# A change to a kernel

A Trainium2 kernel in raw Bass for eight cores. Each change is traced through the code before it is run; then its result is given, and at the end why.

## The inputs

From the reference program:

~~~python
D_MODEL = 2048
BATCH = 4
SEQ = 2048
DEPTH = 1
MEM_LEN = 256
HEAD_DIM = 128
POOL_WINDOWS = (2, 4, 8, 16)
POOL_WIDTH = D_MODEL // 4
POOL_GROUP = POOL_WIDTH // len(POOL_WINDOWS)
ATTN_WIDTH = D_MODEL - POOL_WIDTH
DILATED_PAIRS = ((128, 1), (512, 4), (2048, 16))
ATTN_HEADS = ATTN_WIDTH // HEAD_DIM
HEADS_PER_GROUP = ATTN_HEADS // len(DILATED_PAIRS)
ATTN_OUT_WIDTH = HEADS_PER_GROUP * HEAD_DIM
IN_PROJ_WIDTH = POOL_WIDTH + 3 * ATTN_WIDTH
MIX_OUT_WIDTH = POOL_WIDTH + ATTN_OUT_WIDTH
CROSS_HEADS = 4
CROSS_HEAD_DIM = D_MODEL // CROSS_HEADS
D_FF = 11 * D_MODEL // 4
ROPE_THETA = 10000.0
EPS = 1e-6
BAND_BLOCK = 64
NEG = -1e30
def setup_inputs(seed: int = 0) -> dict:
    key = jax.random.key(seed)
    ks = jax.random.split(key, 24)
    def w(k, shape, fan_in):
        return jax.random.normal(k, shape, jnp.float32) * (fan_in ** -0.5)
    def gain(k, shape):
        return 1.0 + 0.05 * jax.random.normal(k, shape, jnp.float32)
    x = jax.random.normal(ks[0], (BATCH, SEQ, D_MODEL), jnp.float32)
    mem = jax.random.normal(ks[1], (BATCH, MEM_LEN, D_MODEL), jnp.float32)
    offs = jax.random.randint(ks[2], (BATCH, 1), 0, 1024, dtype=jnp.int32)
    positions = (jnp.arange(SEQ, dtype=jnp.int32)[None, :] + offs).astype(jnp.int32)
    L = DEPTH
    return {
        "x": x,
        "mem": mem,
        "positions": positions,
        "ffn1_norm": gain(ks[3], (L, D_MODEL)),
        "ffn1_w_gate": w(ks[4], (L, D_MODEL, D_FF), D_MODEL),
        "ffn1_w_up": w(ks[5], (L, D_MODEL, D_FF), D_MODEL),
        "ffn1_w_down": w(ks[6], (L, D_FF, D_MODEL), D_FF),
        "mix_norm": gain(ks[7], (L, D_MODEL)),
        "w_in": w(ks[8], (L, D_MODEL, IN_PROJ_WIDTH), D_MODEL),
        "pool_w": w(ks[9], (L, len(POOL_WINDOWS), POOL_GROUP, POOL_GROUP), POOL_GROUP),
        "pool_scale": gain(ks[10], (L, POOL_WIDTH)),
        "w_out": w(ks[11], (L, MIX_OUT_WIDTH, D_MODEL), MIX_OUT_WIDTH),
        "cross_norm": gain(ks[12], (L, D_MODEL)),
        "mem_norm": gain(ks[13], (L, D_MODEL)),
        "w_cq": w(ks[14], (L, D_MODEL, D_MODEL), D_MODEL),
        "w_ck": w(ks[15], (L, D_MODEL, D_MODEL), D_MODEL),
        "w_cv": w(ks[16], (L, D_MODEL, D_MODEL), D_MODEL),
        "w_co": w(ks[17], (L, D_MODEL, D_MODEL), D_MODEL),
        "ffn2_norm": gain(ks[18], (L, D_MODEL)),
        "ffn2_w_gate": w(ks[19], (L, D_MODEL, D_FF), D_MODEL),
        "ffn2_w_up": w(ks[20], (L, D_MODEL, D_FF), D_MODEL),
        "ffn2_w_down": w(ks[21], (L, D_FF, D_MODEL), D_FF),
        "final_norm": gain(ks[22], (D_MODEL,)),
    }
~~~

## The kernel

This version passes the check below. Parts that the changes do not touch are left out, as marked.

~~~python
import numpy as np
import concourse.bass as bass
import concourse.mybir as mybir
from concourse.bass_utils import run_bass_kernel_spmd
F32 = mybir.dt.float32
BF16 = mybir.dt.bfloat16
I32 = mybir.dt.int32
AF = mybir.ActivationFunctionType
ALU = mybir.AluOpType
AX = mybir.AxisListType
D = 2048
NT = 1024
KC = 16
NF = 44
DFF = 5632
G = 11
# ... lines 17 to 31 left out
    def up(self, key, by=1):
        self.n += by
        self.table[key] = self.n
        return by
    def also(self, key):
        self.table[key] = self.n
    def at(self, key):
        return self.table.get(key, 1)
# ... lines 40 to 43 left out
    def wait_ge(self, count, value):
        if value > self.seen.get(count.name, 0):
            self.seen[count.name] = value
            self.e.wait_ge(count.h, value)
def ffn_order(gi):
    fs = list(range(gi * G, gi * G + G))
    if gi == 0:
        for hf in range(2):
# ... lines 52 to 55 left out
    for f in fs:
        for part in ('gate', 'up'):
            for hf in range(2):
                yield (part, f, hf)
def down_order(p, gi):
# ... lines 61 to 93 stand in the diff
    for t in range(tiles):
        steps.append(('score', j, g, t))
# ... lines 96 to 122 left out
    for part, f, hf in ffn_order(gi):
# ... lines 124 to 141 left out
        for hf in range(2):
            yield ('cw', oc, hf)
def program(nc, table):
    def din(name, shape, dt=F32):
        return nc.dram_tensor(name, list(shape), dt, kind="ExternalInput").ap()
    xT_own = din("xT_own", [D, NT])
    xT_oth = din("xT_oth", [D, NT])
    memT = din("memT", [D, 256])
    pos_own = din("pos_own", [128, NT], I32)
    pos_oth = din("pos_oth", [128, NT], I32)
    cst = din("cst", [128, 64])
# ... lines 153 to 159 stand in the diff
    w2gu = din("w2gu", [2 * NF, 128, KC * 128])
    w2d = din("w2d", [NG, KC, 128, G * 128])
# ... lines 162 to 169 left out
    outT = nc.dram_tensor("outT", [D, NT], F32, kind="ExternalOutput").ap()
    scr_k = nc.dram_tensor("scr_k", [12, 128, NT], BF16).ap()
    scr_a = nc.dram_tensor("scr_a", [2, 128, KC, 512], BF16).ap()
    scr_b = nc.dram_tensor("scr_b", [KC, 128, 8, 128], BF16).ap()
    scr_v = nc.dram_tensor("scr_v", [12, 128, 16, 128], BF16).ap()
    top = [SBUF0]
    def sb(name, shape, dt):
        size = {F32: 4, I32: 4, BF16: 2}[dt]
        for n in shape[1:]:
            size *= n
        at = top[0]
        top[0] = at + (size + 31) // 32 * 32
        assert top[0] <= 229344, name
        return nc.alloc_sbuf_tensor_at(name, list(shape), dt, offset=at)
    HB = sb("HB", [128, KC, NT], F32)
    XN = sb("XN", [128, KC, NT], BF16)
    WFM = [sb("wfm%d" % i, [128, KC, 128], BF16) for i in range(NWFM)]
    CST = sb("CST", [128, 64], F32)
# ... lines 188 to 199 stand in the diff
    COS2 = sb("COS2", [128, NT], F32)
    SIN2 = sb("SIN2", [128, NT], F32)
    shared = top[0]
    ACTB = [sb("actb%d" % i, [128, NT], BF16) for i in range(G)]
# ... lines 204 to 206 left out
    COS = sb("cos1", [128, NT], F32)
    SIN = sb("sin1", [128, NT], F32)
    angles_at = top[0]
    MN = sb("mn", [128, KC, 256], BF16)
    top[0] = made
    RSM = sb("rsm", [128, 256], F32)
    KVH = sb("kvh", [128, 4, 256], BF16)
# ... lines 214 to 220 left out
    OQF = [sb("qfo%d" % i, [128, 512], F32) for i in range(2)]
    OT1 = sb("t1o", [128, 512], F32)
    OT2 = sb("t2o", [128, 512], F32)
    KST = [sb("kst%d" % i, [128, NT], BF16) for i in range(2)]
    OVT = [sb("vts%d" % i, [128, NT], BF16) for i in range(2)]
    VST = [sb("vst%d" % i, [128, 16, 128], BF16) for i in range(2)]
    MF = [sb("mf%d" % i, [128, 4, 256], F32) for i in range(4)]
    SQM = [sb("sqm%d" % i, [128, 256], F32) for i in range(2)]
    ACM = sb("acm", [128, 256], F32)
# ... lines 230 to 233 left out
    QF = [sb("qfw%d" % i, [128, 512], F32) for i in range(2)]
    T1, T2 = SQG[0], SQG[1]
    QG = sb("qg", [128, 3, NT], BF16)
    KG = sb("kg", [128, 3, 2 * NT], BF16)
    VG = sb("vg", [128, 3, 16, 128], BF16)
# ... lines 239 to 245 left out
    UP = sb("up", [128, NT + 16], F32)
    A1 = sb("a1", [128, NT + 16], F32)
# ... lines 248 to 254 left out
    AQK = [sb("aqk%d" % i, [128, KC, 512], BF16) for i in range(2)]
    PX = [sb("px%d" % i, [128, 512], F32) for i in range(2)]
    PN = [sb("pn%d" % i, [128, 512], BF16) for i in range(2)]
# ... lines 258 to 261 left out
    PS = [nc.alloc_psum_tensor("ps%d" % i, [128, 512], F32) for i in range(8)]
    PSB = PS[7][:].bitcast(BF16)
    PSB3 = PSB.rearrange("p (t d) -> p t d", d=128)
    PSC3 = [PS[b][:].bitcast(BF16).rearrange("p (t d) -> p t d", d=128) for b in (6, 7)]
    pe_done = Count(nc, "pe_done", table)
    act_done = Count(nc, "act_done", table)
    dve_done = Count(nc, "dve_done", table)
    const_in = Count(nc, "const_in", table)
    x_in = [[Count(nc, "x_in%d_%d" % (c, hf), table) for hf in range(2)] for c in range(KC)]
    xo_in = [[Count(nc, "xo_in%d_%d" % (c, hf), table) for hf in range(2)] for c in range(KC // 2)]
# ... lines 272 to 274 left out
    mem_in = [Count(nc, "mem_in%d" % i, table) for i in range(4)]
# ... lines 276 to 280 left out
    ko_in = [Count(nc, "ko_in%d" % i, table) for i in range(3)]
    vo_in = [Count(nc, "vo_in%d" % i, table) for i in range(3)]
    k_out = [Count(nc, "k_out%d" % i, table) for i in range(2)]
    v_out = [Count(nc, "v_out%d" % i, table) for i in range(2)]
    out_out = Count(nc, "out_out", table)
    pe, act, dve, pool, sp = (Engine(e) for e in (nc.tensor, nc.scalar, nc.vector, nc.gpsimd, nc.sync))
    bank_of = table.setdefault('bank_of', {})
    emptied = table.setdefault('emptied', {})
    SCL = 128 ** -0.5
    SCC = 512 ** -0.5
    def hs(hf):
        return slice(hf * 512, (hf + 1) * 512)
    def tile_ap(buf2d, g, t):
        if g == 0:
            return buf2d[:, t * 128:(t + 1) * 128]
        if g == 1:
            r, lb = t // 2, t % 2
            return buf2d[:, 512 * lb + r:512 * lb + 512:4]
# ... lines 299 to 317 stand in the diff
            for t in range(8 if g < 2 else 2):
                att_index[j, g, t] = len(att_index)
    staged = {}
    for kind, hh, u in MEMORY:
        if kind in ('cq', 'co'):
            staged[kind, hh, u] = len(staged)
    norms = ['f1o', 'mixo', 'f1w', 'mixw', 'crs', 'f2', 'fin']
    RS = {name: RSS[i % 2] for i, name in enumerate(norms)}
    before = {name: norms[i - 1] for i, name in enumerate(norms) if i}
    gain_col = {'f1o': 0, 'mixo': 1, 'f1w': 0, 'mixw': 1, 'crs': 2, 'mem': 3, 'f2': 4, 'fin': 5}
    rope_keys = []
    for st in oth_order():
# ... lines 330 to 332 left out
    for st in mixer_order():
        if st[0] in 'qk':
            rope_keys.append(st)
    rope_index = {k: i for i, k in enumerate(rope_keys)}
# ... lines 337 to 344 stand in the diff
            before = tenant.get(b)
            tenant[b] = key
            bank_of[key] = b
            if before in emptied:
                which, value = emptied[before]
                pe.wait_ge(act_done if which == 'act' else dve_done, value)
            return PS[b]
        def next_bank(key, ring):
            b = rings[ring][turn[ring] % len(rings[ring])]
            turn[ring] += 1
            return open_bank(key, b)
        def weights():
            m = loads[0]
            loads[0] += 1
            s = m % NWFM
            pe.wait_ge(w_in[s], 16 * (m // NWFM + 1))
            return WFM[s]
        def used():
            pe_done.also(('wfm', loads[0] - 1))
# ... lines 364 to 374 left out
        def project(key, ring, wt, nk, rhs, w=512):
            ps = next_bank(key, ring)
            for k in range(nk):
                ins = nc.tensor.matmul(ps[:, 0:w], wt[:, k, :], rhs(k), start=k == 0, stop=k == nk - 1)
            ins.then_inc(pe_done.h, pe_done.up(key))
        def stat(name, hf, ring):
            ps = next_bank(('st', name, hf), ring)
            pe.wait_ge(dve_done, dve_done.at(('acc', name, hf)))
            nc.tensor.matmul(ps[:], ONF[:], ACC[:, hs(hf)], start=True, stop=True).then_inc(
                pe_done.h, pe_done.up(('st', name, hf)))
# ... lines 385 to 393 left out
        def memory(kind, hh, u):
# ... lines 395 to 407 left out
            else:
                flat = wt[:].rearrange("p k c -> p (k c)")
                for mt in range(2):
                    ps = next_bank((kind, hh, u, mt), 'F')
                    pe.wait_ge(dve_done, dve_done.at(('cv', hh, 3)))
                    for cc in range(4):
                        ins = nc.tensor.matmul(ps[:], KVH[:, cc, mt * 128:(mt + 1) * 128],
                                               flat[:, cc * 512:(cc + 1) * 512], start=cc == 0, stop=cc == 3)
# ... lines 416 to 429 stand in the diff
        def ffn(p, name):
# ... lines 431 to 467 left out
        def transposes(key, src, g, rows):
            open_bank(key, 7)
            for n, t in enumerate(rows):
                out = PSB[:, n * 128:(n + 1) * 128] if g < 2 else PSB[0:64, n * 128:(n + 1) * 128]
                ins = nc.tensor.transpose(out, tile_ap(src, g, t), IDB[:])
            ins.then_inc(pe_done.h, pe_done.up(key))
# ... lines 474 to 477 left out
        for st in oth_order():
            if st[0] in 'vk':
# ... lines 480 to 513 stand in the diff
            if st[0] in 'qkv':
                kind, j, g, hf = st
                if hf == 0:
                    wt = weights()
# ... lines 518 to 581 left out
        for st in cross_order():
# ... lines 583 to 612 left out
        for hf in range(2):
            stat('fin', hf, 'F')
    def scalar_program():
# ... lines 616 to 630 left out
        def gained(name, c, hf):
            col = gain_col[name] * KC + c
            nc.scalar.activation(out=XN[:, c, hs(hf)], in_=HB[:, c, hs(hf)], func=AF.Copy,
                                 scale=GN[:, col:col + 1]).then_inc(act_done.h, act_done.up(('xn', name, hf, c)))
# ... lines 635 to 686 left out
        ffn(0, 'f1o', 'mixo')
# ... lines 688 to 708 stand in the diff
            elif st[0] == 'k':
                hd, hf = st[1:]
                i = rope_index['ko', hd, hf]
# ... lines 712 to 722 stand in the diff
                sq('f1w', hf * KC + c, c, hf)
        end('oth')
        begin('oth')
# ... lines 726 to 731 stand in the diff
        emptied['st', 'mem', 0] = ('act', act_done.n)
        ffn(1, 'f1w', 'mixw')
        for hf in range(2):
            root('mixw', hf)
        for st in mixer_order():
            if st[0] in 'qk':
                kind, j, g, hf = st
# ... lines 739 to 747 left out
            elif st[0] == 'vt':
# ... lines 749 to 751 left out
                for rb in range(1 if g < 2 else 2):
                    act.wait_ge(pe_done, pe_done.at(('vt', j, g, rb)))
                    rows = slice(0, 128) if g < 2 else slice(0, 64)
                    nc.scalar.copy(out=VG[rows, g, rb * 8:(rb + 1) * 8, :], in_=PSB3[rows]).then_inc(
                        act_done.h, act_done.up(('vtc', j, g)))
                    emptied['vt', j, g, rb] = ('act', act_done.n)
# ... lines 758 to 764 stand in the diff
                nc.scalar.activation(out=PEX[i % 2][:, 0:w], in_=PS[bank_of[st]][:, 0:w], func=AF.Exp,
# ... lines 766 to 794 left out
        for st in cross_order():
# ... lines 796 to 823 left out
        for hf in range(2):
            root('fin', hf)
    def vector_program():
        V = nc.vector
        def own():
            dve.wait_ge(dve_done, dve_done.n)
# ... lines 830 to 834 left out
        def gained(name, c, hf):
            col = gain_col[name] * KC + c
            V.tensor_scalar(out=XN[:, c, hs(hf)], in0=HB[:, c, hs(hf)], scalar1=GN[:, col:col + 1], scalar2=None,
                            op0=ALU.mult).then_inc(dve_done.h, dve_done.up(('xn', name, hf, c)))
# ... lines 839 to 913 left out
        def angles():
            for n in range(4):
                tag, sl = 'ow'[n // 2], hs(n % 2)
                S, C = ((SIN, COS), (SIN2, COS2))[n // 2]
# ... lines 918 to 961 left out
        def scale_tables(name, S, C):
            for T in (C, S):
# ... lines 964 to 977 stand in the diff
            dve.wait_ge(act_done, act_done.at(('px', i)))
# ... lines 979 to 999 left out
        ffn(0, 'f1o', 'mixo')
# ... lines 1001 to 1050 stand in the diff
        ffn(1, 'f1w', 'mixw')
        inverse('mixw')
# ... lines 1053 to 1055 left out
        for st in mixer_order():
            if st[0] == 'v':
# ... lines 1058 to 1061 left out
                V.tensor_tensor(out=VTS[:, hs(hf)], in0=PS[bank_of[st]][:], in1=RS['mixw'][:, hs(hf)],
                                op=ALU.mult).then_inc(dve_done.h, dve_done.up(st))
                emptied[st] = ('dve', dve_done.n)
            elif st[0] == 'swap':
                kind, j, g, hf = st[1:]
                i = rope_index[st[1:]] % 2
                if j:
# ... lines 1069 to 1075 stand in the diff
                keys, vals, mcol, qw = score_tile(g, t)
                w = len(keys) * qw
# ... lines 1078 to 1109 left out
            elif st[0] == 'merge':
# ... lines 1111 to 1114 left out
                V.tensor_tensor(out=CCA[:, j, :], in0=NUM[:], in1=DEN[:], op=ALU.mult).then_inc(
# ... lines 1116 to 1118 left out
        W_ = NT + 16
        for g in range(4):
# ... lines 1121 to 1136 stand in the diff
                V.tensor_tensor(out=B4[:, 2:W_ - 1], in0=A1[:, 1:W_ - 2], in1=A1[:, 3:W_], op=ALU.add).then_inc(
                    dve_done.h, dve_done.up('sum4'))
                cur = B4
                own()
            if g >= 2:
                V.tensor_tensor(out=A1[:, 4:W_ - 3], in0=B4[:, 2:W_ - 5], in1=B4[:, 6:W_ - 1], op=ALU.add).then_inc(
                    dve_done.h, dve_done.up('sum8'))
                cur = A1
                own()
            if g >= 3:
                V.tensor_tensor(out=B4[:, 8:W_ - 7], in0=A1[:, 4:W_ - 11], in1=A1[:, 12:W_ - 3], op=ALU.add).then_inc(
# ... lines 1148 to 1157 stand in the diff
                dve_done.h, dve_done.up(('pl', g)))
        order = down_order(1, 0)
        for n, (oc, hf) in enumerate(order):
            dve.wait_ge(pe_done, pe_done.at(('wo', oc, hf)))
            V.tensor_tensor(out=HB[:, oc, hs(hf)], in0=PS[bank_of['wo', oc, hf]][:], in1=HB[:, oc, hs(hf)],
                            op=ALU.add).then_inc(dve_done.h, dve_done.up(('h', 'wo', oc, hf)))
# ... lines 1164 to 1171 left out
        V.reciprocal(out=RSC[:], in_=RSC[:]).then_inc(dve_done.h, dve_done.up('rsc'))
        own()
        V.tensor_scalar(out=RSC[:], in0=RSC[:], scalar1=SCC, scalar2=None, op0=ALU.mult).then_inc(
            dve_done.h, dve_done.up('rsc'))
        order = f2_order
        n = 0
        for st in cross_order():
# ... lines 1179 to 1205 left out
        for hf in range(2):
# ... lines 1207 to 1215 left out
    def weights_program():
        loads = [0]
        downs = [0]
        def load(src, nk):
            m = loads[0]
            loads[0] += 1
# ... lines 1222 to 1230 stand in the diff
            m = downs[0]
            downs[0] += 1
# ... lines 1233 to 1237 left out
        def ffn(p, Wgu, Wd, stage):
            for gi in range(NG):
                order = [oc for oc, hf in down_order(p, gi) if hf == 0 or (p == 2 and gi == NG - 1)]
                seen = []
                for part, f, hf in ffn_steps(p, gi):
# ... lines 1243 to 1260 left out
                    if p == 0 and gi == 0 and len(seen) == 20:
                        nc.gpsimd.dma_start(out=MSK[:], in_=masks).then_inc(mask_in.h, mask_in.up(0, 16))
                        nc.gpsimd.dma_start(out=IDB[:], in_=ident_in).then_inc(mask_in.h, mask_in.up(1, 16))
                for oc in order[NWD:]:
                    load_down(Wd, gi, oc)
        ffn(0, w1gu, w1d, None)
# ... lines 1267 to 1273 stand in the diff
            if st[0] in 'qkv' and st[3] == 0:
                load(win2[(st[1] * 3 + st[2]) * 3 + 'qkv'.index(st[0])], KC)
# ... lines 1276 to 1285 left out
        for st in cross_order():
# ... lines 1287 to 1293 left out
    def moves_program():
# ... lines 1295 to 1297 left out
        for hf in range(2):
# ... lines 1299 to 1301 left out
        for n, (dst, src) in enumerate([(CST, cst), (EDGE, edge), (PSC, pscale)]):
# ... lines 1303 to 1309 left out
        for n, (c, hf) in enumerate(down_order(0, NG - 1)):
# ... lines 1311 to 1315 left out
        sp.wait_ge(act_done, act_done.at(('end', ('ffn', 0))))
        sp.wait_ge(dve_done, dve_done.at(('end', ('ffn', 0))))
        for i in range(4):
            nc.sync.dma_start(out=MF[i][:], in_=memT.rearrange("(c p) t -> p c t", p=128)[:, 4 * i:4 * i + 4, :]).then_inc(
                mem_in[i].h, mem_in[i].up('mem', 16))
# ... lines 1321 to 1338 stand in the diff
        for (kind, hh, u), i in staged.items():
            sp.wait_ge(act_done, act_done.at(('staged', i)))
# ... lines 1341 to 1350 left out
        sp.wait_ge(act_done, act_done.at(('end', ('ffn', 1))))
        sp.wait_ge(dve_done, dve_done.at(('end', ('ffn', 1))))
        for st in mixer_order():
            if st[0] == 'k' and st[3] == 1:
                kind, j, g, hf = st
# ... lines 1356 to 1369 stand in the diff
                        vo_in[g].h, vo_in[g].up(j, 16))
        for i in range(2):
            sp.wait_ge(st_out[i], st_out[i].at(30 + i))
        sp.wait_ge(pe_done, pe_done.at(('pw', 3, 1)))
        for hp in range(2):
            nc.sync.dma_start(out=AQK[hp][:], in_=scr_a[hp]).then_inc(a_in[hp].h, a_in[hp].up('a', 16))
        ov = outT.rearrange("(c p) t -> p c t", p=128)
        for hf in range(2):
# ... lines 1378 to 1395 left out
def _fm(W, nk):
    K, C = W.shape
# ... lines 1398 to 1400 left out
def kernel(x, mem, positions, ffn1_norm, ffn1_w_gate, ffn1_w_up, ffn1_w_down, mix_norm, w_in, pool_w, pool_scale,
# ... lines 1402 to 1405 left out
    mem = np.asarray(mem, f32)
    positions = np.asarray(positions, np.int32)
# ... lines 1408 to 1410 left out
        return np.ascontiguousarray(np.stack([a, b], axis=1).reshape(2 * NF, 128, KC * 128))
# ... lines 1412 to 1420 left out
    for hd in range(12):
# ... lines 1422 to 1441 left out
    gains = np.ascontiguousarray(np.concatenate(
        [pc(ffn1_norm[0]), pc(mix_norm[0]), pc(cross_norm[0]), pc(mem_norm[0]), pc(ffn2_norm[0]), pc(final_norm)],
        axis=1))
    pscale = np.ascontiguousarray(np.asarray(pool_scale, f32)[0].reshape(4, 128).T)
    ident = np.eye(128, dtype=f32)
    ii = np.arange(128)[:, None]
    jj = np.arange(128)[None, :]
# ... lines 1449 to 1495 stand in the diff
            "poolw": poolw, "wout": woutf, "wcqt": wcqt, "wck": wckf, "wcv": wcvf, "wcom": wcom,
# ... lines 1497 to 1500 left out
    res = run_bass_kernel_spmd(nc, in_maps, core_ids=list(range(8)))
# ... lines 1502 to 1506 stand in the diff
~~~

## The check

Each version is built for the chip and then run in the instruction-level simulator with its race detector on. The run must end, and the outputs must be finite and agree with the reference within bounds. A version can fail by a data race, a semaphore race, a deadlock, NaN or inf, wrong values, a read of memory that it has not written, or a refusal by the build. The simulator fills memory that was never written with NaN and refuses most reads of bytes that still belong to an earlier tile.

## Change 1, to the kernel above

~~~diff
--- before.py
+++ after.py
@@ -61,33 +61,42 @@
     if p == 2 and gi == NG - 1:
         return [(oc, hf) for hf in range(2) for oc in range(KC)]
     return [(oc, hf) for oc in range(KC) for hf in range(2)]
+OTH_WIDTH = {0: 128, 1: 512, 2: NT}
+OTH_HEADS = [4 * g + j for j in range(4) for g in (2, 0, 1)]
+def oth_pieces(hd):
+    w = OTH_WIDTH[hd // 4]
+    return [(hf, min(w, 512)) for hf in range((w + 511) // 512)]
 def oth_order():
-    late, stats = [], []
-    for hd in range(12):
-        for hf in range(2):
-            yield ('v', hd, hf)
-            yield from late[:1]
-            late = late[1:]
-            yield from stats[:1]
-            stats = stats[1:]
-        late.append(('vt', hd))
-        if hd == 5:
-            stats = [('stat', c, hf) for hf in range(2) for c in range(KC)]
-        if hd == 6:
-            yield ('tables',)
-    for hd in range(12):
-        for hf in range(2):
-            yield ('k', hd, hf)
-            yield from late[:2]
-            late = late[2:]
-            yield from stats[:1]
-            stats = stats[1:]
-            late.append(('swap', hd, hf))
-    yield from late
+    late = []
+    stats = [('stat', c, hf) for hf in range(2) for c in range(KC)]
+    mems = [('mem', c) for c in range(KC)]
+    age = 0
+    for kind in 'vk':
+        for n, hd in enumerate(OTH_HEADS):
+            for hf, w in oth_pieces(hd):
+                yield (kind, hd, hf)
+                age += 1
+                while late and late[0][0] + 2 <= age:
+                    yield late.pop(0)[1]
+                if kind == 'k':
+                    late.append((age, ('swap', hd, hf)))
+                    many = 1 + (n % 3 == 0)
+                else:
+                    many = n >= 6
+                    for _ in range(2 if n >= 3 else 0):
+                        if mems:
+                            yield mems.pop(0)
+                for _ in range(many):
+                    if stats:
+                        yield stats.pop(0)
+            if kind == 'v':
+                late.append((age, ('vt', hd)))
+                if n % 3 == 1:
+                    yield ('halo', n // 3)
+    for _, st in late:
+        yield st
     yield from stats
-    for g in range(4):
-        for hf in range(2):
-            yield ('halo', g, hf)
+    yield ('memstat',)
 def att_steps(j, g):
     tiles = 8 if g < 2 else 2
     steps = []
@@ -153,7 +162,7 @@
     edge = din("edge", [128, 64])
     gains = din("gains", [128, 6 * KC])
     pscale = din("pscale", [128, 4])
-    masks = din("masks", [128, 1664])
+    masks = din("masks", [128, 896])
     ident_in = din("ident", [128, 128])
     w1gu = din("w1gu", [2 * NF, 128, KC * 128])
     w1d = din("w1d", [NG, KC, 128, G * 128])
@@ -188,12 +197,12 @@
     EDGE = sb("EDGE", [128, 64], F32)
     GN = sb("GN", [128, 6 * KC], F32)
     PSC = sb("PSC", [128, 4], F32)
-    MSK = sb("MSK", [128, 1664], BF16)
+    MSK = sb("MSK", [128, 896], BF16)
     IDB = sb("IDB", [128, 128], BF16)
     ONF = sb("ONF", [128, 128], F32)
     ONB = sb("ONB", [128, 128], BF16)
     EPSB = sb("EPSB", [128, 1], F32)
-    UPH = sb("UPH", [128, 4, 16], F32)
+    UPH = sb("UPH", [128, 4, 8], F32)
     SQG = [sb("sqg%d" % i, [128, 512], F32) for i in range(3)]
     RSS = [sb("RS%d" % i, [128, NT], F32) for i in range(2)]
     ACC = sb("ACC", [128, NT], F32)
@@ -299,19 +308,19 @@
         return buf2d[:, t:NT:16]
     def score_tile(g, t):
         if g == 0:
-            kts = [(t - 1) % 16, t, t + 1]
+            kts = [kt for kt in (t - 1, t, t + 1) if kt >= 0]
             keys = [KG[:, g, kt * 128:(kt + 1) * 128] for kt in kts]
-            vals = [VG[:, g, kt if kt < 8 else (8 if kt == 8 else 15), :] for kt in kts]
-            return keys, vals, 384 if t == 0 else (768 if t == 7 else 0), 128
+            vals = [VG[:, g, kt, :] for kt in kts]
+            return keys, vals, 0 if t else 128, 128
         if g == 1:
             r, lb = t // 2, t % 2
-            lts = [(lb - 1) % 4, lb, lb + 1]
+            lts = [0, 1, 2] if lb else [0, 1]
             keys = [KG[:, g, 512 * lt + r:512 * lt + 512:4] for lt in lts]
-            vals = [VG[:, g, (r * 2 + lt) if lt < 2 else (8 + r * 2 + (lt - 2)), :] for lt in lts]
-            return keys, vals, 384 if lb == 0 else 768, 128
+            vals = [VG[:, g, (r * 2 + lt) if lt < 2 else 8 + r, :] for lt in lts]
+            return keys, vals, 0 if lb else 128, 128
         keys = [KG[:, g, (t * 8 + r8):2 * NT:16] for r8 in range(8)]
         vals = [VG[:, g, t * 8 + r8, :] for r8 in range(8)]
-        return keys, vals, 1152, 64
+        return keys, vals, 384, 64
     att_index = {}
     for j in range(4):
         for g in range(3):
@@ -337,8 +346,8 @@
     f2_order = [st[1:] for st in cross_order() if st[0] == 'cw']
     def tensor_program():
         tenant = {}
-        turn = {'A': 0, 'B': 0, 'C': 0, 'M': 0, 'F': 0, 'X': 0, 'T': 0}
-        rings = {'A': [0, 1, 6], 'B': [2, 3], 'C': [4, 5], 'M': [6], 'F': list(range(8)), 'X': list(range(6)), 'T': [6, 7]}
+        turn = {'A': 0, 'B': 0, 'C': 0, 'F': 0, 'O': 0, 'X': 0, 'T': 0}
+        rings = {'A': [0, 1, 6], 'B': [2, 3], 'C': [4, 5], 'F': list(range(8)), 'O': list(range(7)), 'X': list(range(6)), 'T': [6, 7]}
         loads = [0]
         downs = [0]
         def open_bank(key, b):
@@ -416,14 +425,15 @@
                     ins.then_inc(pe_done.h, pe_done.up((kind, hh, u, mt)))
             used()
             pe_done.also(('used', kind, hh, u))
-        def project_x(key, ring, wt, name, hf):
+        def project_x(key, ring, wt, name, hf, w=512):
             ps = next_bank(key, ring)
             for k in range(KC):
-                if name == 'f2':
+                if name == 'f2' or (name == 'f1w' and k % 2):
                     pe.wait_ge(act_done, act_done.at(('xn', name, hf, k)))
                 else:
                     pe.wait_ge(dve_done, dve_done.at(('xn', name, hf, k)))
-                ins = nc.tensor.matmul(ps[:], wt[:, k, :], XN[:, k, hs(hf)], start=k == 0, stop=k == KC - 1)
+                ins = nc.tensor.matmul(ps[:, 0:w], wt[:, k, :], XN[:, k, hf * 512:hf * 512 + w], start=k == 0,
+                                       stop=k == KC - 1)
             ins.then_inc(pe_done.h, pe_done.up(key))
         def end(stage):
             pe_done.also(('end', stage))
@@ -480,34 +490,35 @@
                 kind, hd, hf = st
                 if hf == 0:
                     wt = weights()
-                project_x(('o' + kind, hd, hf), 'B' if kind == 'v' else 'A', wt, 'mixo', hf)
-                if hf == 1:
+                project_x(('o' + kind, hd, hf), 'O', wt, 'mixo', hf, min(OTH_WIDTH[hd // 4], 512))
+                if hf == oth_pieces(hd)[-1][0]:
                     used()
-                if st == ('v', 0, 1):
-                    stat('mixo', 0, 'C')
-                    stat('mixo', 1, 'C')
+                if st == ('v', OTH_HEADS[0], 0):
+                    stat('mixo', 0, 'O')
+                    stat('mixo', 1, 'O')
+            elif st[0] == 'memstat':
+                ps = next_bank(('st', 'mem', 0), 'O')
+                pe.wait_ge(dve_done, dve_done.at(('acm', KC - 1)))
+                nc.tensor.matmul(ps[:, 0:256], ONF[:], ACM[:], start=True, stop=True).then_inc(
+                    pe_done.h, pe_done.up(('st', 'mem', 0)))
             elif st[0] == 'vt':
                 hd = st[1]
-                if hd == 8:
-                    ps = next_bank(('st', 'mem', 0), 'C')
-                    pe.wait_ge(dve_done, dve_done.at(('acm', KC - 1)))
-                    nc.tensor.matmul(ps[:, 0:256], ONF[:], ACM[:], start=True, stop=True).then_inc(
-                        pe_done.h, pe_done.up(('st', 'mem', 0)))
-                pe.wait_ge(dve_done, dve_done.at(('ov', hd, 1)))
-                if hd < 8:
-                    transposes(('ovt', hd, 0), OVT[hd % 2][:], hd // 4, range(8))
+                g, i = hd // 4, OTH_HEADS.index(hd) % 2
+                pe.wait_ge(dve_done, dve_done.at(('ov', hd, oth_pieces(hd)[-1][0])))
+                if g < 2:
+                    open_bank(('ovt', hd, 0), 7)
+                    for r in range(4 if g else 1):
+                        src = OVT[i][:, r:512:4] if g else OVT[i][:, 0:128]
+                        ins = nc.tensor.transpose(PSB[:, r * 128:(r + 1) * 128], src, IDB[:])
+                    ins.then_inc(pe_done.h, pe_done.up(('ovt', hd, 0)))
                 else:
-                    transposes(('ovt', hd, 0), OVT[hd % 2][:], 2, range(8))
-                    transposes(('ovt', hd, 1), OVT[hd % 2][:], 2, range(8, 16))
+                    transposes(('ovt', hd, 0), OVT[i][:], 2, range(8))
+                    transposes(('ovt', hd, 1), OVT[i][:], 2, range(8, 16))
                 pe_done.also(('ovtdone', hd))
             elif st[0] == 'halo':
-                g, hf = st[1:]
-                if hf == 0:
-                    wt = weights()
-                at = slice(1016, 1024) if hf == 0 else slice(0, 8)
-                project(('halo', g, hf), 'A', wt, KC, lambda k: XN[:, k, at], 8)
-                if hf == 1:
-                    used()
+                wt = weights()
+                project(('halo', st[1]), 'O', wt, KC, lambda k: XN[:, k, 0:8], 8)
+                used()
         end('oth')
         ffn(1, 'f1w')
         for st in mixer_order():
@@ -688,21 +699,17 @@
         act.wait_ge(const_in, const_in.at('all'))
         for hf in range(2):
             root('mixo', hf)
-        for c in range(KC):
-            act.wait_ge(mem_in[c // 4], 16)
-            if c >= 3:
-                act.wait_ge(dve_done, dve_done.at(('acm', c - 2)))
-            nc.scalar.activation(out=SQM[c % 2][:] if c else ACM[:], in_=MF[c // 4][:, c % 4, :],
-                                 func=AF.Square).then_inc(act_done.h, act_done.up(('sqm', c)))
         for st in oth_order():
             if st[0] == 'vt':
                 hd = st[1]
-                if hd >= 2:
-                    act.wait_ge(v_out[hd % 2], 16 * (hd // 2))
-                for rb in range(1 if hd < 8 else 2):
+                g, n = hd // 4, OTH_HEADS.index(hd)
+                if n >= 2:
+                    act.wait_ge(v_out[n % 2], 16 * (n // 2))
+                rows = slice(0, 128) if g < 2 else slice(0, 64)
+                for rb in range(2 if g == 2 else 1):
+                    w = (1, 4, 8)[g]
                     act.wait_ge(pe_done, pe_done.at(('ovt', hd, rb)))
-                    rows = slice(0, 128) if hd < 8 else slice(0, 64)
-                    nc.scalar.copy(out=VST[hd % 2][rows, rb * 8:(rb + 1) * 8, :], in_=PSB3[rows]).then_inc(
+                    nc.scalar.copy(out=VST[n % 2][rows, rb * 8:rb * 8 + w, :], in_=PSB3[rows, 0:w, :]).then_inc(
                         act_done.h, act_done.up(('vst', hd, rb)))
                     emptied['ovt', hd, rb] = ('act', act_done.n)
                 act_done.also(('vst', hd))
@@ -712,11 +719,18 @@
                 if i >= 2:
                     act.wait_ge(dve_done, dve_done.at(('orope',) + rope_keys[i - 2][1:]))
                 act.wait_ge(pe_done, pe_done.at(('ok', hd, hf)))
-                ps = PS[bank_of['ok', hd, hf]]
-                nc.scalar.copy(out=OQF[i % 2][64:128, :], in_=ps[0:64, :]).then_inc(
+                ps, w = PS[bank_of['ok', hd, hf]], min(OTH_WIDTH[hd // 4], 512)
+                nc.scalar.copy(out=OQF[i % 2][64:128, 0:w], in_=ps[0:64, 0:w]).then_inc(
                     act_done.h, act_done.up(('oqf', hd, hf)))
-                nc.scalar.copy(out=OQF[i % 2][0:64, :], in_=ps[64:128, :]).then_inc(
+                nc.scalar.copy(out=OQF[i % 2][0:64, 0:w], in_=ps[64:128, 0:w]).then_inc(
                     act_done.h, act_done.up(('oqf', hd, hf)))
+            elif st[0] == 'mem':
+                c = st[1]
+                act.wait_ge(mem_in[c // 4], 16)
+                if c >= 3:
+                    act.wait_ge(dve_done, dve_done.at(('acm', c - 2)))
+                nc.scalar.activation(out=SQM[c % 2][:] if c else ACM[:], in_=MF[c // 4][:, c % 4, :],
+                                     func=AF.Square).then_inc(act_done.h, act_done.up(('sqm', c)))
             elif st[0] == 'stat':
                 c, hf = st[1:]
                 act.wait_ge(x_in[c][hf], 16)
@@ -726,6 +740,9 @@
         for i in range(2):
             act.wait_ge(k_out[i], 96)
             act.wait_ge(v_out[i], 96)
+        for hf in range(2):
+            for c in range(1, KC, 2):
+                gained('f1w', c, hf)
         act.wait_ge(pe_done, pe_done.at(('st', 'mem', 0)))
         nc.scalar.activation(out=RSM[:], in_=PS[bank_of['st', 'mem', 0]][:, 0:256], func=AF.Sqrt, bias=EPSB[:],
                              scale=1.0 / D).then_inc(act_done.h, act_done.up('rootm'))
@@ -758,7 +775,8 @@
             elif st[0] == 'score':
                 j, g, t = st[1:]
                 i = att_index[j, g, t]
-                w = 384 if g < 2 else 512
+                keys, vals, mcol, qw = score_tile(g, t)
+                w = len(keys) * qw
                 if i >= 2:
                     act.wait_ge(dve_done, dve_done.at(('ptn', i - 2)))
                 act.wait_ge(pe_done, pe_done.at(st))
@@ -964,14 +982,14 @@
                 for hf in range(2):
                     V.tensor_tensor(out=T[:, hs(hf)], in0=T[:, hs(hf)], in1=RS[name][:, hs(hf)], op=ALU.mult).then_inc(
                         dve_done.h, dve_done.up(('scaled', name)))
-        def rotate(key, swapped, cos, sin, t1, t2, out, done):
+        def rotate(key, swapped, cos, sin, t1, t2, out, done, w=512):
             own()
-            V.tensor_tensor(out=t1[:], in0=PS[bank_of[key]][:], in1=cos, op=ALU.mult).then_inc(
+            V.tensor_tensor(out=t1, in0=PS[bank_of[key]][:, 0:w], in1=cos, op=ALU.mult).then_inc(
                 dve_done.h, dve_done.up('t1'))
             emptied[key] = ('dve', dve_done.n)
-            V.tensor_tensor(out=t2[:], in0=swapped, in1=sin, op=ALU.mult).then_inc(dve_done.h, dve_done.up('t2'))
+            V.tensor_tensor(out=t2, in0=swapped, in1=sin, op=ALU.mult).then_inc(dve_done.h, dve_done.up('t2'))
             own()
-            V.tensor_tensor(out=out, in0=t1[:], in1=t2[:], op=ALU.add).then_inc(dve_done.h, dve_done.up(done))
+            V.tensor_tensor(out=out, in0=t1, in1=t2, op=ALU.add).then_inc(dve_done.h, dve_done.up(done))
         def normalise(i):
             if i >= 2:
                 dve.wait_ge(pe_done, pe_done.at(('ct', i - 2)))
@@ -1001,50 +1019,53 @@
         inverse('mixo')
         own()
         scale_tables('mixo', SIN, COS)
-        for c in range(KC):
-            dve.wait_ge(mem_in[c // 4], 16)
-            col = gain_col['mem'] * KC + c
-            V.tensor_scalar(out=MN[:, c, :], in0=MF[c // 4][:, c % 4, :], scalar1=GN[:, col:col + 1], scalar2=None,
-                            op0=ALU.mult).then_inc(dve_done.h, dve_done.up(('mn', c)))
-            if c:
-                dve.wait_ge(act_done, act_done.at(('sqm', c)))
-                own()
-                V.tensor_tensor(out=ACM[:], in0=SQM[c % 2][:], in1=ACM[:], op=ALU.add).then_inc(
-                    dve_done.h, dve_done.up(('acm', c)))
         own()
         for st in oth_order():
             if st[0] == 'v':
                 hd, hf = st[1:]
-                if hd >= 2:
-                    dve.wait_ge(pe_done, pe_done.at(('ovtdone', hd - 2)))
+                n, w = OTH_HEADS.index(hd), min(OTH_WIDTH[hd // 4], 512)
+                if n >= 2:
+                    dve.wait_ge(pe_done, pe_done.at(('ovtdone', OTH_HEADS[n - 2])))
                 key = ('ov', hd, hf)
                 dve.wait_ge(pe_done, pe_done.at(key))
-                V.tensor_tensor(out=OVT[hd % 2][:, hs(hf)], in0=PS[bank_of[key]][:], in1=RS['mixo'][:, hs(hf)],
-                                op=ALU.mult).then_inc(dve_done.h, dve_done.up(key))
+                V.tensor_tensor(out=OVT[n % 2][:, hf * 512:hf * 512 + w], in0=PS[bank_of[key]][:, 0:w],
+                                in1=RS['mixo'][:, hf * 512:hf * 512 + w], op=ALU.mult).then_inc(
+                    dve_done.h, dve_done.up(key))
                 emptied[key] = ('dve', dve_done.n)
+            elif st[0] == 'mem':
+                c = st[1]
+                dve.wait_ge(mem_in[c // 4], 16)
+                col = gain_col['mem'] * KC + c
+                V.tensor_scalar(out=MN[:, c, :], in0=MF[c // 4][:, c % 4, :], scalar1=GN[:, col:col + 1], scalar2=None,
+                                op0=ALU.mult).then_inc(dve_done.h, dve_done.up(('mn', c)))
+                if c:
+                    dve.wait_ge(act_done, act_done.at(('sqm', c)))
+                    own()
+                    V.tensor_tensor(out=ACM[:], in0=SQM[c % 2][:], in1=ACM[:], op=ALU.add).then_inc(
+                        dve_done.h, dve_done.up(('acm', c)))
             elif st[0] == 'stat':
                 c, hf = st[1:]
                 add_square('f1w', hf * KC + c, c, hf)
             elif st[0] == 'swap':
                 hd, hf = st[1:]
+                n, w = OTH_HEADS.index(hd), min(OTH_WIDTH[hd // 4], 512)
                 i = rope_index['ko', hd, hf] % 2
-                if hd >= 2:
-                    dve.wait_ge(k_out[hd % 2], 16 * (hd // 2))
+                if n >= 2:
+                    dve.wait_ge(k_out[n % 2], 16 * (n // 2))
                 dve.wait_ge(act_done, act_done.at(('oqf', hd, hf)))
-                rotate(('ok', hd, hf), OQF[i][:], COS[:, hs(hf)], SIN[:, hs(hf)], OT1, OT2,
-                       KST[hd % 2][:, hs(hf)], ('orope', hd, hf))
+                part = slice(hf * 512, hf * 512 + w)
+                rotate(('ok', hd, hf), OQF[i][:, 0:w], COS[:, part], SIN[:, part], OT1[:, 0:w], OT2[:, 0:w],
+                       KST[n % 2][:, part], ('orope', hd, hf), w)
             elif st[0] == 'halo':
-                g, hf = st[1:]
-                dve.wait_ge(pe_done, pe_done.at(('halo', g, hf)))
-                at = slice(1016, 1024) if hf == 0 else slice(0, 8)
-                V.scalar_tensor_tensor(out=UPH[:, g, hf * 8:(hf + 1) * 8], in0=PS[bank_of['halo', g, hf]][:, 0:8],
-                                       scalar=CST[:, 2 + hf:3 + hf], in1=RS['mixo'][:, at], op0=ALU.mult,
-                                       op1=ALU.mult).then_inc(dve_done.h, dve_done.up(('halo', g, hf)))
-                emptied['halo', g, hf] = ('dve', dve_done.n)
+                key = ('halo', st[1])
+                dve.wait_ge(pe_done, pe_done.at(key))
+                V.tensor_tensor(out=UPH[:, st[1], :], in0=PS[bank_of[key]][:, 0:8], in1=RS['mixo'][:, 0:8],
+                                op=ALU.mult).then_inc(dve_done.h, dve_done.up(key))
+                emptied[key] = ('dve', dve_done.n)
         end('oth')
         begin('oth')
         for hf in range(2):
-            for c in range(KC):
+            for c in range(0, KC, 2):
                 gained('f1w', c, hf)
         dve.wait_ge(act_done, act_done.at('rootm'))
         V.reciprocal(out=RSM[:], in_=RSM[:]).then_inc(dve_done.h, dve_done.up('rsm'))
@@ -1069,7 +1090,7 @@
                     dve.wait_ge(pe_done, pe_done.at(('score', j - 1, g, 7 if g < 2 else 1)))
                 dve.wait_ge(act_done, act_done.at(('qf',) + st[1:]))
                 out = QG[:, g, hs(hf)] if kind == 'q' else KG[:, g, hs(hf)]
-                rotate(st[1:], QF[i][:], COS2[:, hs(hf)], SIN2[:, hs(hf)], T1, T2, out, ('rope',) + st[1:])
+                rotate(st[1:], QF[i][:], COS2[:, hs(hf)], SIN2[:, hs(hf)], T1[:], T2[:], out, ('rope',) + st[1:])
             elif st[0] == 'score':
                 j, g, t = st[1:]
                 i = att_index[j, g, t]
@@ -1121,16 +1142,20 @@
             if g:
                 dve.wait_ge(pe_done, pe_done.at(('pw', g - 1, 1)))
             own()
-            V.tensor_copy(out=UP[:, 0:8], in_=UPH[:, g, 0:8]).then_inc(dve_done.h, dve_done.up('halo0'))
-            V.tensor_copy(out=UP[:, NT + 8:NT + 16], in_=UPH[:, g, 8:16]).then_inc(dve_done.h, dve_done.up('halo1'))
+            if g == 0:
+                V.memset(UP[:, 0:8], 0.0).then_inc(dve_done.h, dve_done.up('halo0'))
+            V.tensor_copy(out=UP[:, NT + 8:NT + 16], in_=UPH[:, g, :]).then_inc(dve_done.h, dve_done.up('halo1'))
             for hf in range(2):
                 dve.wait_ge(pe_done, pe_done.at(('u', g, hf)))
                 V.tensor_tensor(out=UP[:, 8 + hf * 512:8 + (hf + 1) * 512], in0=PS[bank_of['u', g, hf]][:],
                                 in1=RS['mixw'][:, hs(hf)], op=ALU.mult).then_inc(dve_done.h, dve_done.up(('up', g, hf)))
                 emptied['u', g, hf] = ('dve', dve_done.n)
             own()
-            V.tensor_tensor(out=A1[:, 1:W_], in0=UP[:, 1:W_], in1=UP[:, 0:W_ - 1], op=ALU.add).then_inc(
-                dve_done.h, dve_done.up('sum2'))
+            V.scalar_tensor_tensor(out=A1[:, 1:W_], in0=UP[:, 0:W_ - 1], scalar=CST[:, 2:3], in1=UP[:, 1:W_],
+                                   op0=ALU.mult, op1=ALU.add).then_inc(dve_done.h, dve_done.up('sum2'))
+            own()
+            V.scalar_tensor_tensor(out=A1[:, 1:W_ - 1], in0=UP[:, 2:W_], scalar=CST[:, 3:4], in1=A1[:, 1:W_ - 1],
+                                   op0=ALU.mult, op1=ALU.add).then_inc(dve_done.h, dve_done.up('sum2'))
             cur = A1
             own()
             if g >= 1:
@@ -1148,10 +1173,8 @@
                     dve_done.h, dve_done.up('sum16'))
                 cur = B4
                 own()
-            V.tensor_tensor(out=cur[:, 8:16], in0=cur[:, 8:16], in1=EDGE[:, g * 16:g * 16 + 8], op=ALU.mult).then_inc(
+            V.tensor_tensor(out=cur[:, 8:16], in0=cur[:, 8:16], in1=EDGE[:, g * 8:g * 8 + 8], op=ALU.mult).then_inc(
                 dve_done.h, dve_done.up('edge0'))
-            V.tensor_tensor(out=cur[:, NT:NT + 8], in0=cur[:, NT:NT + 8], in1=EDGE[:, g * 16 + 8:g * 16 + 16],
-                            op=ALU.mult).then_inc(dve_done.h, dve_done.up('edge1'))
             own()
             V.scalar_tensor_tensor(out=PL[:], in0=cur[:, 8:NT + 8], scalar=1.0 / (2, 4, 8, 16)[g],
                                    in1=UP[:, 8:NT + 8], op0=ALU.mult, op1=ALU.subtract).then_inc(
@@ -1222,9 +1245,6 @@
             s = m % NWFM
             if m >= NWFM:
                 pool.wait_ge(pe_done, pe_done.at(('wfm', m - NWFM)))
-            elif m:
-                c, hf = ((3, 0), (5, 0), (7, 0), (3, 1))[m - 1]
-                pool.wait_ge(xo_in[c][hf], 16)
             nc.gpsimd.dma_start(out=WFM[s][:, 0:nk, :], in_=src.rearrange("p (k c) -> p k c", c=128)[:, 0:nk, :]).then_inc(
                 w_in[s].h, w_in[s].up(m, 16))
         def load_down(Wd, gi, oc):
@@ -1267,7 +1287,7 @@
         for st in oth_order():
             if st[0] in 'vk' and st[2] == 0:
                 load(win1[2 * st[1] + (1 if st[0] == 'v' else 0)], KC)
-            elif st[0] == 'halo' and st[2] == 0:
+            elif st[0] == 'halo':
                 load(win1[24 + st[1]], KC)
         ffn(1, w1gu, w1d, 'oth')
         for st in mixer_order():
@@ -1321,18 +1341,17 @@
         for st in oth_order():
             if st[0] == 'vt':
                 hd = st[1]
+                g, n = hd // 4, OTH_HEADS.index(hd)
+                rows, w = (slice(0, 128), (1, 4)[g]) if g < 2 else (slice(0, 64), 16)
                 sp.wait_ge(act_done, act_done.at(('vst', hd)))
-                if hd < 8:
-                    nc.sync.dma_start(out=scr_v[hd][:, 0:8, :], in_=VST[hd % 2][:, 0:8, :]).then_inc(
-                        v_out[hd % 2].h, v_out[hd % 2].up(hd, 16))
-                else:
-                    nc.sync.dma_start(out=scr_v[hd][0:64], in_=VST[hd % 2][0:64]).then_inc(
-                        v_out[hd % 2].h, v_out[hd % 2].up(hd, 16))
-            elif st[0] == 'swap' and st[2] == 1:
+                nc.sync.dma_start(out=scr_v[hd][rows, 0:w, :], in_=VST[n % 2][rows, 0:w, :]).then_inc(
+                    v_out[n % 2].h, v_out[n % 2].up(hd, 16))
+            elif st[0] == 'swap' and st[2] == oth_pieces(st[1])[-1][0]:
                 hd = st[1]
-                sp.wait_ge(dve_done, dve_done.at(('orope', hd, 1)))
-                nc.sync.dma_start(out=scr_k[hd], in_=KST[hd % 2][:]).then_inc(
-                    k_out[hd % 2].h, k_out[hd % 2].up(hd, 16))
+                n, w = OTH_HEADS.index(hd), OTH_WIDTH[hd // 4]
+                sp.wait_ge(dve_done, dve_done.at(('orope', hd, st[2])))
+                nc.sync.dma_start(out=scr_k[hd][:, 0:w], in_=KST[n % 2][:, 0:w]).then_inc(
+                    k_out[n % 2].h, k_out[n % 2].up(hd, 16))
         for i in range(2):
             sp.wait_ge(k_out[i], 96)
             sp.wait_ge(v_out[i], 96)
@@ -1356,14 +1375,16 @@
                 hd = 4 * g + j
                 if j:
                     sp.wait_ge(pe_done, pe_done.at(('score', j - 1, g, 7 if g < 2 else 1)))
-                nc.sync.dma_start(out=KG[:, g, NT:2 * NT], in_=scr_k[hd]).then_inc(ko_in[g].h, ko_in[g].up(j, 16))
+                w = OTH_WIDTH[g]
+                nc.sync.dma_start(out=KG[:, g, NT:NT + w], in_=scr_k[hd][:, 0:w]).then_inc(ko_in[g].h, ko_in[g].up(j, 16))
             elif st[0] == 'vt':
                 j, g = st[1:]
                 hd = 4 * g + j
                 if j:
                     sp.wait_ge(pe_done, pe_done.at(('den', j - 1, g, 7 if g < 2 else 1)))
                 if g < 2:
-                    nc.sync.dma_start(out=VG[:, g, 8:16, :], in_=scr_v[hd][:, 0:8, :]).then_inc(
+                    w = (1, 4)[g]
+                    nc.sync.dma_start(out=VG[:, g, 8:8 + w, :], in_=scr_v[hd][:, 0:w, :]).then_inc(
                         vo_in[g].h, vo_in[g].up(j, 16))
                 else:
                     nc.sync.dma_start(out=VG[64:128, g, :, :], in_=scr_v[hd][0:64]).then_inc(
@@ -1449,47 +1470,34 @@
     m_prev = (ii >= jj + 64).astype(f32)
     m_own = (np.abs(ii - jj) <= 64).astype(f32)
     m_next = (ii <= jj - 64).astype(f32)
-    z = np.zeros((128, 128), f32)
-    li, ei = ii // 2, ii % 2
-    lj, ej = jj // 2, jj % 2
-    same = (ei == ej)
+    l2i = np.arange(128)[:, None]
+    l2j = np.arange(64)[None, :]
+    m2 = np.tile(((l2i < 64) | ((l2i - 64) <= l2j)).astype(f32), (1, 8))
+    masks = np.ascontiguousarray(np.concatenate([m_prev, m_own, m_next, m2], axis=1))
     invf = (10000.0 ** (-(np.arange(64, dtype=f32)) / 64.0)).astype(f32)
     in_maps = []
     for c in range(8):
         b, half = c // 2, c % 2
-        own = slice(half * NT, (half + 1) * NT)
-        oth = slice((1 - half) * NT, (2 - half) * NT)
+        step = 1 if half == 0 else -1
+        xs, ps = x[b][::step], positions[b][::step]
         cst = np.zeros((128, 64), f32)
         cst[:, 0] = np.concatenate([invf, invf])
         cst[:64, 1] = -1.0
         cst[64:, 1] = 1.0
-        cst[:, 2] = 1.0 if half == 1 else 0.0
-        cst[:, 3] = 1.0 if half == 0 else 0.0
+        cst[:, 2] = 1.0 if half == 0 else 0.0
+        cst[:, 3] = 1.0 if half == 1 else 0.0
         edge = np.ones((128, 64), f32)
         for gi, w in enumerate((2, 4, 8, 16)):
-            t = np.arange(NT) + half * NT
+            t = np.arange(2048)[::step][0:8]
             lo = np.clip(t - w // 2, 0, 2048)
             hi = np.clip(t + w - w // 2, 0, 2048)
-            corr = (w / (hi - lo)).astype(f32)
-            edge[:, gi * 16:gi * 16 + 8] = corr[None, 0:8]
-            edge[:, gi * 16 + 8:gi * 16 + 16] = corr[None, NT - 8:NT]
-        m01 = np.concatenate([m_prev, m_own, m_next], axis=1)
-        m01_first = np.concatenate([m_prev if half == 1 else z, m_own, m_next], axis=1)
-        m01_last = np.concatenate([m_prev, m_own, m_next if half == 0 else z], axis=1)
-        l2i = np.arange(128)[:, None]
-        l2j = np.arange(64)[None, :]
-        if half == 0:
-            m2s = ((l2i < 64) | ((l2i - 64) <= l2j)).astype(f32)
-        else:
-            m2s = ((l2i < 64) | ((l2i - 64) >= l2j)).astype(f32)
-        m2 = np.tile(m2s, (1, 8))
-        masks = np.ascontiguousarray(np.concatenate([m01, m01_first, m01_last, m2], axis=1))
+            edge[:, gi * 8:gi * 8 + 8] = (w / (hi - lo)).astype(f32)[None, :]
         in_maps.append({
-            "xT_own": np.ascontiguousarray(x[b, own, :].T),
-            "xT_oth": np.ascontiguousarray(x[b, oth, :].T),
+            "xT_own": np.ascontiguousarray(xs[:NT].T),
+            "xT_oth": np.ascontiguousarray(xs[NT:].T),
             "memT": np.ascontiguousarray(mem[b].T),
-            "pos_own": np.ascontiguousarray(np.broadcast_to(positions[b, own][None, :], (128, NT))),
-            "pos_oth": np.ascontiguousarray(np.broadcast_to(positions[b, oth][None, :], (128, NT))),
+            "pos_own": np.ascontiguousarray(np.broadcast_to(ps[None, :NT], (128, NT))),
+            "pos_oth": np.ascontiguousarray(np.broadcast_to(ps[None, NT:], (128, NT))),
             "cst": cst, "edge": edge, "gains": gains, "pscale": pscale, "masks": masks,
             "ident": ident,
             "w1gu": w1gu, "w1d": w1d, "w2gu": w2gu, "w2d": w2d, "win1": win1, "win2": win2,
@@ -1502,5 +1510,5 @@
     out = np.empty((4, 2048, D), f32)
     for c in range(8):
         b, half = c // 2, c % 2
-        out[b, half * NT:(half + 1) * NT, :] = res.results[c]["outT"].T
+        out[b, half * NT:(half + 1) * NT, :] = res.results[c]["outT"].T[::1 - 2 * half]
     return out
~~~

### Trace

1. Diff hunks in order.
- `oth_order` is rewritten: heads run 8,0,4,9,1,5,…; widths are 128/512/1024; new `mem` and `memstat` steps; `halo` loses its half; `tables` goes.
- `masks`/`MSK` shrink from 1664 to 896, `UPH` from 16 to 8.
- `score_tile` uses two or three key tiles and new mask columns.
- Rings: `M` goes, `O` (banks 0–6) comes.
- `project_x` gains `w` and an ACT wait for odd `f1w` chunks.
- PE, ACT, DVE, Pool and SP `oth` loops follow; ACT shares `gained('f1w')`; ACT score width becomes `len(keys) * qw`.
- `rotate` takes sliced views.
- Pool sum: memset left halo, two scaled adds, no right edge.
- The first-load waits on `xo_in` are dropped.
- Host: half 1 is reversed in time and the output flipped back.

2. Does the sequence come out whole? `oth_pieces`: group 0 gives [(0,128)], group 1 [(0,512)], group 2 [(0,512),(1,512)], so 16 pieces per kind. `mems` at two per v piece from n=3: 4+2+2+4+2+2 = 16, all issued. `stats`: v from n=6 gives 8; k gives 4·2·2 + 8 = 24; total 32. `many = n >= 6` is a bool, legal in `range`. Halos come at n=1,4,7,10, four in all. The printed loops never handled `tables`.

3. Weight slots. Pool loads at `st[2] == 0` for v/k and at each `halo`; PE calls `weights()` at the same steps and `used()` after the last piece. A halo follows its head's last piece, so the rotation agrees. The removed `xo_in` waits guarded first fills of WFM slots, which hold nothing earlier; they only paced DMAs.

4. Can the late steps deadlock? Ages: v8 1–2, v0 3, v4 4 then vt8, v9 5 then vt0, 6 then vt4. DVE at v4 (n=2) waits `ovtdone` of 8, which PE issues after v4's matmuls. Of DVE, PE's vt8 needs only `('ov', 8, 1)`, already behind DVE. At v9, vt0 likewise needs of DVE only ov0. A middle trip, v5 (n=5), waits vt9, popped right after it, needing ov(9,1). No cycle.

5. The k side: ACT at rope i waits `orope` of i-2, whose swap is popped just after k(i). DVE reaches that swap after steps whose ACT parts precede k(i), and it needs `oqf` of i-2, already written. Last heads: leftover swaps are flushed before `memstat`. `k_out[n % 2]` to `16 * (n // 2)` is the DMA of head n-2; six per parity gives the final 96. `v_out` counts alike.

6. Banks. Ring O: v(8,0) 0, stats 1 and 2, v(8,1) 3, v0 4, halo0 5, v4 6, v(9,0) 0, v(9,1) 1. Is bank 1 free then? PE's vt8 has waited on ov(8,1), which DVE computes after `inverse('mixo')`, so after ACT's root. At most three `ok` banks stay open awaiting swaps, out of seven. ACT and DVE both read an `ok` bank, but DVE waits `oqf` first. Bank 7 passes by `emptied['ovt', hd, rb]`. Ring `M` appears in no printed line; hidden uses cannot be judged.

7. Reads of unwritten bytes? Group 0: OVT 0:128 written, transposed into PSB 0:128, ACT copies w=1, SP stores `0:1`, later loads `VG[:, g, 8:9]`; t=7 uses kts 6,7,8, KG 1024:1152, loaded with w=128. Group 1: four transposes r:512:4, VST 0:4, VG 8:12; lb=1 uses `8 + r` and KG 1024+r:1536:4, loaded. Group 2: 64 rows, 16 blocks, whole width. All reads lie inside what was moved.

8. Masks. t=0 gives two tiles, `mcol` 128, width 256, ending at 384: own and next. So do group 1's tiles with `lb` = 0; group 0's others and group 1's with `lb` = 1 start at 0, width 384. Group 2 starts at 384, width 512, ending at 896. Is half 1 right under one mask? Reversed, its other half follows its own, bands are symmetric, and NT is a multiple of 16, so residues line up. PE's score and value loops are left out; DVE's context line already uses `len(keys) * qw`.

9. `mem` interleaved: ACT c=0 writes ACM, c=1 SQM[1], c=2 SQM[0], c=3 waits acm 1. DVE at c waits `sqm` c. ACT's square and DVE's add meet in the same step, so no waiting loop. `memstat` waits acm 15. The VectorE warning that DRAIN does not order a read after a write, as the Trainium skill puts it (VectorE: DVE Perf Modes), is met by `own()` before the ACM add.

10. ACT writing odd XN `f1w` chunks: are PE's `mixo` reads over? `begin('oth')` is unseen, but ACT also waits `k_out` 96 on both parities; those DMAs follow every `orope`, which follows every k matmul, and PE's matmuls complete in program order (TensorE: Matmul & The Clock Gate), so halos and v are done too. HB was awaited by `x_in` in `stat`. PE waits `act_done.at(('xn', name, hf, k))`, the key `gained` raises. DVE's later HB updates follow PE groups that followed those ACT reads.

11. Pool sums, W_=1040. Half 0: A1[i]=UP[i-1]+UP[i]; half 1: UP[i]+UP[i+1]. The second add has A1 as in1 and out at identical indices, after `own()`. Suspicion: A1[1039] lacks its right neighbour on half 1. Largest output 1031 needs sum8 at 1035, sum4 at 1037, A1 at 1038 = UP[1038]+UP[1039]. The bad element reaches only 1032, outside `cur[:, 8:NT + 8]`. The window becomes [t-7, t+8], the mirror of [t-8, t+7].

12. `UP[:, 0:8]` is zeroed only at g=0; later groups write 8 onward, and `UP` is its own allocation, with A1 placed after it. Half 1's edge uses t = 2047…2040, matching the first eight columns; the other end is interior with halo `XN[:, k, 0:8]` scaled by `RS['mixo'][:, 0:8]`. Memset and `scalar_tensor_tensor` with fp32 `CST` are legal SBUF forms.

13. `rotate`: t1, t2, cos, swapped and out all share w; the mixer passes `T1[:]` and 512. Host: `outT.T[::1 - 2 * half]` restores the reversed rows; positions and x are reversed together.

14. Weighing: no printed line yields a race, cycle or wrong value. The riskiest new access is ACT's odd `f1w` write into XN, closed by the `k_out` wait to 96. What remains is unseen code: the PE attention loops and possible uses of ring `M`. The forecast is a pass.

Verdict before the run: it passes the check (chance of passing: 83 in 100).

### Result

The version passed the check. It also gave the right result on a Trainium2 chip.

## Why change 1 passed

A near version deadlocked:

~~~text
DeadlockException: Deadlock detected!
simulate(): machine quiescent with 5 timeline(s) still parked — deadlock:
  Core 0: ACT waits for PE, PE waits for ACT.
  Core 0: ACT is stuck at I-19962 (EventSemaphore, just before kernel.py:724): pe_done (Sem100) is 384 and must be >= 385. PE I-5497 (Matmult, kernel.py:436) would add 1, but comes 16 instructions after I-5481, where PE is stuck; 1136 more instructions would add to it.
[cut]
~~~

From that version to this one:

~~~diff
--- before.py
+++ after.py
@@ -94,9 +94,8 @@
                 if n % 3 == 1:
                     yield ('halo', n // 3)
-            elif n == 1:
-                yield ('memstat',)
     for _, st in late:
         yield st
     yield from stats
+    yield ('memstat',)
 def att_steps(j, g):
     tiles = 8 if g < 2 else 2
@@ -1247,7 +1246,4 @@
             if m >= NWFM:
                 pool.wait_ge(pe_done, pe_done.at(('wfm', m - NWFM)))
-            elif m:
-                c, hf = ((3, 0), (5, 0), (7, 0), (3, 1))[m - 1]
-                pool.wait_ge(xo_in[c][hf], 16)
             nc.gpsimd.dma_start(out=WFM[s][:, 0:nk, :], in_=src.rearrange("p (k c) -> p k c", c=128)[:, 0:nk, :]).then_inc(
                 w_in[s].h, w_in[s].up(m, 16))
~~~

The fragile place is the PSUM bank that holds the memory statistic. ACT drains it only after the whole `oth_order()` loop: the `RSM` activation and `emptied['st', 'mem', 0] = ('act', act_done.n)` stand behind it. The change puts that statistic on ring `O`, whose seven banks v, k and halo share, so reopening the bank inside the loop makes PE wait for work ACT has not reached. `yield ('memstat',)` as the last step prevents this: no later step of the loop opens an `O` bank.

The near version yielded it after k head 0 (`elif n == 1`). Counting the printed order, the seventh opening after it is k(10,1), which takes the same bank. PE likely stops there in `open_bank`. The message fits: PE is stuck at I-5481, 16 instructions before I-5497, the last of 16 matmuls in `project_x`, while ACT waits for `pe_done` 385 just before its `OQF` copy. The message names neither bank nor key. The removed `xo_in` waits are on Pool, outside the named cycle.

In the starting kernel this statistic went to ring `C`, which no v, k or halo step took. The rule, that `open_bank` waits for the former tenant's drain, comes from the code.

The trace in hindsight. The forecast was right. The decisive place was only half seen. Step 6 walked ring `O` through v(9,1) and checked the `ok` banks, and step 9 closed `memstat` with "waits acm 15"; neither asked who empties its bank, though ACT does so only after the loop. Step 14 ranked the odd `f1w` writes riskiest instead. Steps 6 (ring `M`), 8 (the PE attention loops) and 10 (`begin('oth')`) rested partly on left-out lines. The passing run and the correct chip result settle those doubts for this version.

To carry over. When a change moves a PSUM result onto a bank ring shared with a running loop, find where its reader drains it, and count the ring openings between write and drain against the ring's length.
